# A change to a kernel

A Trainium2 kernel in Tile for eight cores. Each change is traced through the code before it is run; then its result is given, and at the end why.

## The inputs

From the reference program:

~~~python
D_MODEL = 1024
BATCH = 1
SEQ = 256
DEPTH = 1
D_MIX = D_MODEL
HEAD_DIM = 64
SB_HEADS = 8
SB_WIDTH = SB_HEADS * HEAD_DIM
SG_HEADS = 8
SG_WIDTH = SG_HEADS * HEAD_DIM
D_IN = 3 * SB_WIDTH + 2 * SG_WIDTH
CHUNK = 128
Q_BLOCK = 128
N_GROUPS = 4
EXPERTS_PER_GROUP = 8
TOP_K = 2
D_EXPERT = 512
EPS = 1e-6
D_CONV = D_MODEL
CONV_A_WIDTH = 31
D_RNN = 1536
N_RNN_HEADS = 16
RNN_HEAD_DIM = D_RNN // N_RNN_HEADS
CONV_B_WIDTH = 4
LRU_C = 8.0
D_FF = 4 * D_MODEL
SPLITS = (D_CONV, D_CONV, D_RNN, D_RNN, D_MODEL, D_MODEL)
D_IN_2 = sum(SPLITS)
_drawn_inputs = setup_float32
def setup_float32(seed=0):
    out = dict(first_inputs(seed))
    for name, value in second_inputs(seed + 1).items():
        if name != "x":
            out[name + "_2"] = value
    return out
def setup_float32(seed=0):
    import zlib
    import numpy as np
    out = dict(_drawn_inputs(seed))
    spreads = {}
    factors = {'sg_norm_g': 16.353,
     'b_spatial': 3.195,
     'sb_out_norm_g': 3.114,
     'sg_out_norm_g': 4.006,
     'b_router_group': 16.848,
     'b_router_expert': 22.877,
     'g_mix_2': 4.595,
     'conv_a_b_2': 14.82,
     'ln_g_2': 57.09,
     'ln_b_2': 54.663,
     'b_rg_a_2': 28.069,
     'b_rg_x_2': 51.592,
     'g_mlp_2': 10.375,
     'g_final_2': 23.217,
     'ffn_norm_g': 4.118,
     'b_in_2': 3.745,
     'conv_b_b_2': 3.859}
    for name, (base, spread) in spreads.items():
        noise = np.random.default_rng([zlib.crc32(name.encode()), seed]).standard_normal(out[name].shape)
        drawn = base * np.exp(spread * noise) if base else spread * noise
        out[name] = __import__('jax').numpy.asarray(drawn.astype(out[name].dtype))
    for name, factor in factors.items():
        out[name] = (out[name] * factor).astype(out[name].dtype)
    return out
def setup_inputs():
    return {k: jnp.asarray(v).astype(jnp.bfloat16) for k, v in setup_float32(0).items()}
~~~

## The kernel

This version passes the check below. Parts that the changes do not touch are left out, as marked.

~~~python
from concourse import mybir
import concourse.bass as bass
F32 = mybir.dt.float32
BF = mybir.dt.bfloat16
ACT = mybir.ActivationFunctionType
OP = mybir.AluOpType
AX = mybir.AxisListType
ALL = ("core_a", "core_b", "hbm")
GROUPS = [list(range(8))]
EPS = 1e-6
NEG = -1.0e30
CAP = 64
NPE = 23
def input_shard_spec():
    return {
        "w_spatial": (None, ALL, None, None),
        "b_spatial": (None, ALL, None),
        "sg_norm_g": (None, ALL),
        "sb_out_norm_g": (None, ALL),
        "sg_out_norm_g": (None, ALL),
        "w_out": (None, None, ALL),
        "w_router_group": (None, ALL, None),
# ... lines 23 to 46 left out
class InOrder:
    def __init__(self, tc, eng):
        self.tc, self.eng = tc, eng
    def __getattr__(self, name):
        call = getattr(self.eng, name)
        def pinned(*args, **kwargs):
            return self.tc.keep_in_program_order(call(*args, **kwargs))
        return pinned
def kernel(tc, ins, outs):
# ... lines 56 to 61 left out
    V, S, G, T = InOrder(tc, nc.vector), InOrder(tc, nc.scalar), nc.gpsimd, nc.tensor
    TO, GO = InOrder(tc, nc.tensor), InOrder(tc, nc.gpsimd)
    from contextlib import ExitStack
    with ExitStack() as st:
        P = st.enter_context(tc.sbuf_pool(name="keep", bufs=1))
        PS = st.enter_context(tc.psum_pool(name="psp", bufs=8))
        g1 = tc.sbuf_pool(name="blk1", bufs=1)
        P1 = g1.__enter__()
        cur = [P1]
        KEEP = set("vt vtc vth gfgm w3 hb hrb sp4 nsp4 wg0 wu0 wm1 wm2 va vb_ vc vd nsp hT w2i wrg wa2 wb2 wo2 gfin ones_f ident_f ident mhalf ones_b selr selr_f selq selq_f invc ninvc dga dgb".split())
        TAGS = dict(wg0="wk1", wm1="wk1", wu0="wk2", wm2="wk2", th0="th", th1="th", th2="th", th3="th", ysb="t4c", xgt="t4a2", xT="t4a2", win="t5a", whi="t5b", ev1="t8", x_sb="t4a", hs="t4a", xhi="t4b", snd="t5a", xlo="t4c", rcv="t5b", snd2="s4b", rcv2="s4c", ofin="s4a",
                    tr="q2a", a2="q2b", hl="q2c", fin="q2a")
        def sb(shape, dt=F32, name=None):
            pool = P if name in KEEP else cur[0]
            if name in TAGS:
                return pool.tile(shape, dt, name=name, tag=TAGS[name])
            return pool.tile(shape, dt, name=name)
        def ps(name, shape=None, dt=F32):
            return PS.tile(shape or [128, 512], dt, name=name, tag="bank")
        SY, SC = nc.sync, nc.scalar
        x_sb = sb([128, 2, 1024], BF, "x_sb")
        ag = sb([8, 128], BF, "ag")
        SC.dma_start(out=ag[:], in_=ins["attn_norm_g"][0].rearrange("(r c) -> r c", c=128))
        vt = sb([32, 128], BF, "vt")
        vb_ = sb([32, 128], BF, "vb_")
        va = sb([16, 128], BF, "va")
        for t_ in (vt, vb_, va):
            V.memset(t_[:], 0.0)
        SC.dma_start(out=vt[0:31, :], in_=ins["conv_a_w_2"][0])
        SC.dma_start(out=vt[31:32, :], in_=ins["conv_a_b_2"])
        for i in range(2):
            SY.dma_start(out=x_sb[:, i, :], in_=ins["x"][0, i * 128:(i + 1) * 128, :])
        win = sb([128, 8, 5, 64], BF, "win")
        win_v = ins["w_in"][0].rearrange("(k p) c -> p k c", p=128)
        for j, off in enumerate((1024, 2048, 0, 1536, 512)):
            SY.dma_start(out=win[:, :, j, :], in_=win_v[:, :, bass.ds(pid_sp * 64 + off, 64)])
        va1 = sb([9, 128], BF, "va1")
# ... lines 99 to 139 left out
        w2i = sb([128, 8, 896], BF, "w2i")
        w2i_v = ins["w_in_2"][0].rearrange("(k p) c -> p k c", p=128)
        for dst, off, wdt in ((0, 0, 128), (128, 1024, 128), (256, 2048, 192), (448, 3584, 192), (640, 5120, 128), (768, 6144, 128)):
            SY.dma_start(out=w2i[:, :, dst:dst + wdt], in_=w2i_v[:, :, bass.ds(pid_sp * wdt + off, wdt)])
        wrg = sb([96, 2, 2, 96], BF, "wrg")
        SY.dma_start(out=wrg[:, 0], in_=ins["w_rg_a_2"][0].rearrange("h i j -> i h j"))
        SY.dma_start(out=wrg[:, 1], in_=ins["w_rg_x_2"][0].rearrange("h i j -> i h j"))
        wa2 = sb([128, 8, 128], BF, "wa2")
        SY.dma_start(out=wa2[:], in_=ins["w_a_out_2"][0].rearrange("(k p) c -> p k c", p=128))
        wb2 = sb([96, 16, 128], BF, "wb2")
        wo2 = sb([128, 8, 128], BF, "wo2")
        gfin = sb([128, 256], BF, "gfin")
        for q in range(4):
            SY.dma_start(out=gfin[32 * q:32 * q + 32, :], in_=ins["g_final_2"][256 * q:256 * q + 256].partition_broadcast(32))
        ones_f = sb([128, 128], F32, "ones_f")
        G.memset(ones_f[:], 1.0)
        ident_f = sb([128, 128], F32, "ident_f")
        G.affine_select(out=ident_f[:], in_=ones_f[:], pattern=[[-1, 128]], compare_op=OP.is_equal, fill=0.0, base=0, channel_multiplier=1)
        ident = sb([128, 128], BF, "ident")
        G.affine_select(out=ident[:], in_=ones_f[:], pattern=[[-1, 128]], compare_op=OP.is_equal, fill=0.0, base=0, channel_multiplier=1)
# ... lines 160 to 164 left out
        G.affine_select(out=negu[:], in_=negones[:], pattern=[[-1, 128]], compare_op=OP.is_ge, fill=0.0, base=0, channel_multiplier=1)
        maskb = sb([128, 128], BF, "maskb")
        G.affine_select(out=maskb[:], in_=zeros_f[:], pattern=[[1, 128]], compare_op=OP.is_gt, fill=NEG, base=0, channel_multiplier=-1)
        su = sb([128, 128], BF, "su")
        G.affine_select(out=su[:], in_=ones_f[:], pattern=[[1, 128]], compare_op=OP.is_gt, fill=0.0, base=0, channel_multiplier=-1)
        ones_b = sb([128, 128], BF, "ones_b")
# ... lines 171 to 175 left out
        mhalf = sb([128, 4], F32, "mhalf")
# ... lines 177 to 179 left out
        invc = sb([128, 1], F32, "invc")
        V.memset(invc[:], 1.0 / 1024)
        ninvc = sb([128, 1], F32, "ninvc")
        V.memset(ninvc[:], -1.0 / 1024)
        def rsqrt(dst, src, scale, eps=EPS):
            n = src.shape[-1]
            if scale == 1.0:
                V.tensor_scalar(dst, src, eps, None, op0=OP.add)
            else:
                V.tensor_scalar(dst, src, scale, eps, op0=OP.mult, op1=OP.add)
            G.tensor_tensor(dst, dst, mhalf[0:src.shape[0], 0:n], op=OP.pow)
        def warm(src, n=6):
            p = ps("warm")
            w = src.shape[-1]
            for _ in range(n):
                TO.matmul(p[:, 0:w], ident[:], src, start=True, stop=True, skip_group_check=True)
# ... lines 196 to 201 left out
        V.tensor_copy(agb[:], pag[:])
        def bcast_rows(col2, name, eng=T):
            p = ps("p_" + name)
            for i in range(2):
                eng.matmul(p[:, i * 128:(i + 1) * 128], col2[:, i:i + 1].to_broadcast([128, 128]), ident_f[:], start=True, stop=True)
            return p
# ... lines 208 to 230 left out
        pk = ps("pk", [64, 256])
        def proj_v(w, n):
            for i in range(2):
                for k in range(8):
                    TO.matmul(pvv[i][:], xT[:, k, i * 128:(i + 1) * 128], w[:, k, 0:2, :], start=n == 0 and k == 0, stop=n == 1 and k == 7)
        def proj_t(dst, lo, hi, w, n):
            for k in range(8):
                TO.matmul(dst[:], w[:, k, lo:hi, :], xT[:, k, :], start=n == 0 and k == 0, stop=n == 1 and k == 7)
# ... lines 239 to 253 left out
        with tc.collective(replica_groups=GROUPS, shared_outs=[ev0[:]], sems=1) as cc:
            cc.remote_dma_broadcast_einops(ev0[:], ssv[:], remote_sem=cc.sems[0], repeat="R p f -> S p R f")
            cc.wait_inc(cc.sems[0], 16, acquire=[ev0[:]])
        rxb = sb([128, 256], F32, "rxb")
        V.tensor_copy(rxb[:], p_rx[:, 0:256])
# ... lines 259 to 276 left out
        G.affine_select(out=wT[:], in_=wT0[:], pattern=[[1, 128]], compare_op=OP.is_ge, fill=0.0, base=0, channel_multiplier=-1)
        pvt = ps("pvt", [128, 32], BF)
        T.transpose(pvt[:], vt[:], ident[0:32, 0:32])
        vtc = sb([128, 32], F32, "vtc")
# ... lines 281 to 320 left out
        psb = ps("psb")
        TO.matmul(psb[0:64, 0:256], v_t[:, 0, :], a0[:], start=True, stop=False, skip_group_check=True)
        TO.matmul(psb[0:64, 128:256], v_t[:, 1, :], a1[:], start=False, stop=True, skip_group_check=True)
        S.activation(msq[64:128, :], mix[64:128, :], ACT.Square)
        for r0, src in ((64, mix[64:128, :]), (0, psb[0:64, 0:256])):
            r = slice(r0, r0 + 64)
            if r0 == 0:
                S.activation(msq[r, :], src, ACT.Square)
            V.tensor_scalar(pay1b[r, 0:256], src, v1c[r, 8:9], None, op0=OP.mult)
            V.scalar_tensor_tensor(pay1b[r, 256:512], src, v1c[r, 8:9], pay1b[r, 0:256], op0=OP.mult, op1=OP.subtract)
        pss = ps("pss", [128, 2, 2])
        for i in range(2):
            TO.matmul(pss[:, i, :], msq[:, i * 128:(i + 1) * 128], sel2[:], start=True, stop=True)
        V.tensor_copy(pay1[:, 256:260], pss[:].rearrange("p a b -> p (a b)"))
        warm(pay1b[:, 0:512], 6)
        ev1 = sb([128, 8, 260], F32, "ev1")
        with tc.collective(replica_groups=GROUPS, shared_outs=[ev1[:]], sems=1) as cc:
            cc.remote_dma_broadcast_einops(ev1[:], pay1[:], remote_sem=cc.sems[0], repeat="R p f -> S p R f")
            cc.wait_inc(cc.sems[0], 16, acquire=[ev1[:]])
        vth = sb([128, 32], F32, "vth")
        V.tensor_scalar(vth[:], vtc[:], 0.5, None, op0=OP.mult)
        dga = sb([128, NPE, 128], BF, "dga")
        def diag_a(lo, hi):
            for j in range(lo, hi):
                V.tensor_scalar(dga[:, j, :], ident[:], vth[:, j:j + 1], None, op0=OP.mult)
        pvb = ps("pvb", [96, 32], BF)
        T.transpose(pvb[:], vb_[:, 0:96], ident[0:32, 0:32])
        vd = sb([96, 32], F32, "vd")
        V.tensor_copy(vd[:], pvb[:])
        nsp = sb([96, 2], F32, "nsp")
        S.activation(nsp[:], vd[:, 14:16], ACT.Softplus, scale=-1.0)
        hrb = sb([96, 4], F32, "hrb")
        G.tensor_scalar(hrb[:], vd[:, 10:14], 0.5, 1.0, op0=OP.mult, op1=OP.mult)
        sp4 = sb([96, 2], F32, "sp4")
        G.tensor_scalar(sp4[:], nsp[:], 4.0, 1.0, op0=OP.mult, op1=OP.mult)
        nsp4 = sb([96, 2], F32, "nsp4")
        G.tensor_scalar(nsp4[:], nsp[:], -4.0, 1.0, op0=OP.mult, op1=OP.mult)
        fgo = sb([128, 1], F32, "fgo")
        V.tensor_copy(fgo[:], v1c[:, bass.ds(pid_dv, 1)])
        wr = sb([128, 36], F32, "wr")
        V.tensor_scalar(wr[:], wr_bf[:], fgo[:], None, op0=OP.mult)
        diag_a(0, 4)
        ss1 = sb([128, 4], F32, "ss1")
# ... lines 364 to 370 left out
        for i in range(2):
            n = 0
            for r in range(8):
                for hl in range(2):
                    c0 = hl * 256 + i * 128
                    T.matmul(pos_b[i][:], ev1b[0:64, r, c0:c0 + 128], wo1[0:64, r, :], start=n == 0, stop=n == 15)
                    T.matmul(pos_g[i][:], ev1b[64:128, r, c0:c0 + 128], wo1[64:128, r, :], start=n == 0, stop=n == 15)
# ... lines 378 to 380 left out
        for i in range(2):
            V.scalar_tensor_tensor(h_own[:, i, :], pos_g[i][:], rs1[:, 2 * i + 1:2 * i + 2], h_own[:, i, :], op0=OP.mult, op1=OP.add)
        hT = sb([128, 256], F32, "hT")
        for i in range(2):
            pht = ps(f"pht{i}", [128, 128])
            T.transpose(pht[:], h_own[:, i, :], ident_f[:])
            V.tensor_copy(hT[:, i * 128:(i + 1) * 128], pht[:])
        plg = ps("plg", [128, 2, 36])
        for i in range(2):
            T.matmul(plg[:, i, :], hT[:, i * 128:(i + 1) * 128], wr[:], start=True, stop=True)
        pay2 = sb([128, 202], F32, "pay2")
        pay2b = pay2[:, 0:128].bitcast(BF)
# ... lines 393 to 398 left out
        with tc.collective(replica_groups=GROUPS, shared_outs=[ev2[:]], sems=1) as cc:
            cc.remote_dma_broadcast_einops(ev2[:], pay2[:], remote_sem=cc.sems[0], repeat="R p f -> S p R f")
            cc.wait_inc(cc.sems[0], 16, acquire=[ev2[:]])
        diag_a(4, 17)
        warm(dga[:, 12:16, :].rearrange("p j c -> p (j c)"), 6)
        dgb = sb([96, 8, 96], BF, "dgb")
# ... lines 405 to 416 left out
        L = sb([128, 2, 36], F32, "L")
# ... lines 418 to 501 left out
                vc = sb([128, 16], F32, "vc")
                V.tensor_copy(vc[:], pv[:])
                gfgm = sb([128, 1], F32, "gfgm")
                G.tensor_tensor(gfgm[:], vc[:, 0:1], vc[:, 1:2], op=OP.mult)
                w3 = sb([128, 2], F32, "w3")
# ... lines 507 to 509 left out
                hb = sb([128, 8], F32, "hb")
# ... lines 511 to 513 left out
                selr = sb([128, 2, 2, 16], BF, "selr")
                V.memset(selr[:], 0.0)
                selr_f = sb([128, 16], F32, "selr_f")
# ... lines 517 to 519 left out
                selq = sb([128, 4, 32], F32, "selq")
                selq_f = sb([128, 32], F32, "selq_f")
# ... lines 522 to 525 left out
        wm1 = sb([128, 8, 512], BF, "wm1")
        wm2 = sb([128, 4, 1024], BF, "wm2")
        for q in range(2):
            for i in range(2):
                T.transpose(pst[:, q, i * 128:(i + 1) * 128], selw[:, i, 2 * q:2 * q + 2, :].rearrange("p e c -> p (e c)"), ident[:])
        S.copy(selT[:], pst[:])
        ysb = sb([128, 2, 1024], BF, "ysb")
        snd = sb([128, 8, 256], BF, "snd")
        def down(q, hf):
            py = ps(f"py{q}{hf}")
            for f in range(4):
                for e in range(2):
                    TO.matmul(py[64 * e:64 * e + 64, :], hte[:, 2 * q + e, f, :], wd[:, 2 * q + e, f, hf * 512:(hf + 1) * 512],
                              start=f == 0, stop=f == 3, tile_position=(0, 64 * e), skip_group_check=True)
            if hf == q:
                S.copy(ysb[:, q, hf * 512:(hf + 1) * 512], py[:])
            else:
                V.tensor_copy(ysb[:, q, hf * 512:(hf + 1) * 512], py[:])
        def scatter(j):
            pm = [ps(f"pm{j}{q}", [128, 256]) for q in range(2)]
            for q in range(2):
                for sl_ in range(2):
                    TO.matmul(pm[q][:], ysb[:, sl_, (2 * j + q) * 128:(2 * j + q + 1) * 128], selT[:, sl_, :], start=sl_ == 0, stop=sl_ == 1)
            V.tensor_copy(snd[:, 2 * j, :], pm[0][:])
            S.copy(snd[:, 2 * j + 1, :], pm[1][:])
        down(0, 0)
        down(1, 0)
        down(0, 1)
        scatter(0)
        down(1, 1)
        scatter(1)
        scatter(2)
        scatter(3)
        rcv = sb([128, 8, 256], BF, "rcv")
        warm(snd[:, 6:8, :].rearrange("p a b -> p (a b)"), 6)
        with tc.collective(replica_groups=GROUPS, shared_outs=[rcv[:]], sems=1) as cc:
            cc.remote_dma_broadcast_einops(rcv[:], snd[:], remote_sem=cc.sems[0], rearrange="R p S f -> S p R f")
            cc.wait_inc(cc.sems[0], 16, acquire=[rcv[:]])
        pmo = ps("pmo", [128, 256])
        for r in range(8):
            T.matmul(pmo[:], ident[:], rcv[:, r, :], start=r == 0, stop=r == 7)
        V.tensor_tensor(hT[:], hT[:], pmo[:], op=OP.add)
        g1.__exit__(None, None, None)
        cur[0] = st.enter_context(tc.sbuf_pool(name="blk2", bufs=1, reuse_waits="tile"))
        up = sb([128, 286], BF, "up")
        G.memset(up[:, 0:30], 0.0)
        xbp = sb([96, 2, 259], BF, "xbp")
        G.memset(xbp[:, :, 0:3], 0.0)
        pay3 = sb([128, 132], F32, "pay3")
        pay3b = pay3[:, 0:128].bitcast(BF)
        sq1 = sb([128, 256], F32, "sq1")
        S.activation(sq1[:], hT[:], ACT.Square)
        V.tensor_scalar(pay3b, hT[:], gfgm[:], None, op0=OP.mult)
        pst3 = ps("pst3", [128, 2, 2])
        for i in range(2):
            T.matmul(pst3[:, i, :], sq1[:, i * 128:(i + 1) * 128], w3[:], start=True, stop=True)
        V.tensor_copy(pay3[:, 128:132], pst3[:].rearrange("p i w -> p (i w)"))
        ev3 = sb([128, 8, 132], F32, "ev3")
        warm(pay3b, 12)
        with tc.collective(replica_groups=GROUPS, shared_outs=[ev3[:]], sems=1) as cc:
            cc.remote_dma_broadcast_einops(ev3[:], pay3[:], remote_sem=cc.sems[0], repeat="R p f -> S p R f")
            cc.wait_inc(cc.sems[0], 16, acquire=[ev3[:]])
        ev3b = ev3[:].bitcast(BF)
        def zmm(c0, m, name, out_=None, eng=T):
            p = ps(name, [m, 256])[:] if out_ is None else out_
            for k in range(8):
                eng.matmul(p, w2i[:, k, c0:c0 + m], ev3b[:, k, 0:256], start=k == 0, stop=k == 7)
            return p
        def zscale(p, m, name):
            t = sb([m, 256], F32, name)
            V.tensor_tensor(t[:], p, cb[0:m, :], op=OP.mult)
            return t
        pva = zmm(0, 128, "pva")
        s3 = sb([128, 2, 2], F32, "s3")
        V.tensor_reduce(s3[:].rearrange("p i w -> p (i w)"), ev3[:, :, 128:132].rearrange("p r f -> p f r"), axis=AX.X, op=OP.add)
        r2 = sb([128, 2], F32, "r2")
        rsqrt(r2[:], s3[:, :, 1], 1.0, EPS * EPS)
        p_c = bcast_rows(r2[:], "c")
        cb = sb([128, 256], F32, "cb")
        V.tensor_copy(cb[:], p_c[:, 0:256])
        pga = zmm(128, 128, "pga")
        pxb = ps("pxb", [96, 2, 256])
        for h in range(2):
            zmm(256 + 96 * h, 96, None, pxb[:, h, :])
        zga = zscale(pga, 128, "zga")
        S.activation(zga[:], zga[:], ACT.Tanh, scale=0.5, bias=hb[:, 0:1])
        zva = zscale(pva, 128, "zva")
        V.tensor_scalar(zva[:], zva[:], vc[:, 5:6], None, op0=OP.add)
        V.scalar_tensor_tensor(up[:, 30:286], zga[:], 1.0, zva[:], op0=OP.add, op1=OP.mult)
        zxb = sb([96, 2, 256], F32, "zxb")
        V.tensor_tensor(zxb[:], pxb[:], cb[0:96, :].unsqueeze(1).to_broadcast([96, 2, 256]), op=OP.mult)
        for h in range(2):
            S.activation(xbp[:, h, 3:259], zxb[:, h, :], ACT.Identity, bias=vd[:, 16 + h:17 + h])
        for t_ in (wb2, wo2):
            V.memset(t_[:, :, 0:1], 0.0)
        V.memset(wm1[:, 0:4, 0:1], 0.0)
        SY.dma_start(out=wb2[:], in_=ins["w_b_out_2"][0].rearrange("(k p) c -> p k c", p=96))
        SY.dma_start(out=wo2[:], in_=ins["w_o_2"][0].rearrange("(k p) c -> p k c", p=128))
        wm1_v = ins["w_1_2"][0].rearrange("(k p) c -> p k c", p=128)
        for k in range(0, 4, 2):
            SY.dma_start(out=wm1[:, k:k + 2, :], in_=wm1_v[:, k:k + 2, :])
        pca = ps("pca", [128, 256])
        def conv_a(lo, hi):
            for j in range(lo, hi):
                T.matmul(pca[:], dga[:, j, :], up[:, j:j + 256], start=j == 0, stop=j == NPE - 1, skip_group_check=True)
        cva = sb([128, 256], F32, "cva")
        V.tensor_scalar(cva[:], up[:, NPE:NPE + 256], vth[:, NPE:NPE + 1], vtc[:, 31:32], op0=OP.mult, op1=OP.add)
        for j in range(NPE + 1, 31):
            V.scalar_tensor_tensor(cva[:], up[:, j:j + 256], vth[:, j:j + 1], cva[:], op0=OP.mult, op1=OP.add)
        conv_a(0, 8)
        pcb = [ps(f"pcb{h}", [96, 256]) for h in range(2)]
        vlr = sb([96, 2, 256], F32, "vlr")
        vlb = sb([96, 2, 256], BF, "vlb")
        for h in range(2):
            for j in range(4):
                T.matmul(pcb[h][:], dgb[:, 2 * j + h, :], xbp[:, h, j:j + 256], start=j == 0, stop=j == 3)
            S.activation(vlb[:, h, :], pcb[h][:], ACT.Identity, bias=vd[:, 8 + h:9 + h])
            V.tensor_scalar(vlr[:, h, :], pcb[h][:], vd[:, 8 + h:9 + h], 0.5, op0=OP.add, op1=OP.mult)
        conv_a(8, 16)
        tr = sb([96, 2, 256], F32, "tr")
        ti = sb([96, 2, 256], F32, "ti")
        prg = [ps(f"prg{h}", [96, 2, 256]) for h in range(2)]
        for h in range(2):
            for w_ in range(2):
                T.matmul(prg[h][:, w_, :], wrg[:, w_, h, :], vlb[:, h, :], start=True, stop=True)
        conv_a(16, NPE)
        ala = sb([96, 2, 256], F32, "ala")
        mlt = sb([96, 2, 256], F32, "mlt")
        a2 = sb([96, 2, 256], F32, "a2")
        for h in range(2):
            S.activation(tr[:, h, :], prg[h][:, 0, :], ACT.Tanh, scale=0.5, bias=hrb[:, h:h + 1])
            S.activation(ala[:, h, :], tr[:, h, :], ACT.Exp, scale=nsp4[:, h:h + 1], bias=nsp4[:, h:h + 1])
            S.activation(mlt[:, h, :], tr[:, h, :], ACT.Tanh, scale=sp4[:, h:h + 1], bias=sp4[:, h:h + 1])
            S.activation(ti[:, h, :], prg[h][:, 1, :], ACT.Tanh, scale=0.5, bias=hrb[:, 2 + h:3 + h])
            GO.tensor_tensor(a2[:, h, :], ala[:, h, :], ala[:, h, :], op=OP.mult)
        uc = sb([128, 2, 256], F32, "uc")
        V.tensor_tensor(uc[:, 0, :], pca[:], cva[:], op=OP.add)
        V.tensor_tensor(uc[:, 1, :], uc[:, 0, :], uc[:, 0, :], op=OP.mult)
        pst4 = ps("pst4", [128, 6])
        for w_ in range(2):
            for i in range(2):
                T.matmul(pst4[:, 2 * w_ + i:2 * w_ + i + 1], uc[:, w_, i * 128:(i + 1) * 128], invc[:], start=True, stop=True)
        for i in range(2):
            TO.matmul(pst4[:, 4 + i:5 + i], uc[:, 0, i * 128:(i + 1) * 128], ninvc[:], start=True, stop=True)
        pay4 = sb([128, 6], F32, "pay4")
        V.tensor_copy(pay4[:], pst4[:])
        ev4 = sb([128, 8, 6], F32, "ev4")
        with tc.collective(replica_groups=GROUPS, shared_outs=[ev4[:]], sems=1) as cc:
            cc.remote_dma_broadcast_einops(ev4[:], pay4[:], remote_sem=cc.sems[0], repeat="R p f -> S p R f")
            cc.wait_inc(cc.sems[0], 16, acquire=[ev4[:]])
        for h in range(2):
            V.scalar_tensor_tensor(mlt[:, h, :], a2[:, h, :], 1.0, mlt[:, h, :], op0=OP.add, op1=OP.mult)
        S.activation(mlt[:], mlt[:], ACT.Sqrt)
        for h in range(2):
            V.scalar_tensor_tensor(ti[:, h, :], ti[:, h, :], 1.0, vlr[:, h, :], op0=OP.add, op1=OP.mult)
        pgb = ps("pgb", [96, 2, 256])
        for h in range(2):
            zmm(448 + 96 * h, 96, None, pgb[:, h, :], TO)
        psab = [zmm(640 + 128 * w_, 128, f"psab{w_}", None, TO) for w_ in range(2)]
        s4 = sb([128, 6], F32, "s4")
        V.tensor_reduce(s4[:], ev4[:].rearrange("p r f -> p f r"), axis=AX.X, op=OP.add)
        V.memset(wm1[:, 4:8, 0:1], 0.0)
        for k in range(4, 8, 2):
            SY.dma_start(out=wm1[:, k:k + 2, :], in_=wm1_v[:, k:k + 2, :])
        mr = sb([128, 4], F32, "mr")
        m2_ = sb([128, 2], F32, "m2_")
        for i in range(2):
            V.scalar_tensor_tensor(m2_[:, i:i + 1], s4[:, i:i + 1], s4[:, 4 + i:5 + i], s4[:, 2 + i:3 + i], op0=OP.mult, op1=OP.add)
        V.tensor_scalar(m2_[:], m2_[:], 0.0, EPS, op0=OP.max, op1=OP.add)
        G.tensor_tensor(mr[:, 2:4], m2_[:], mhalf[:, 0:2], op=OP.pow)
        r1 = sb([128, 2], F32, "r1")
        GO.tensor_scalar(r1[:], s3[:, :, 0], EPS, 1.0, op0=OP.add, op1=OP.mult)
        GO.tensor_tensor(r1[:], r1[:], mhalf[:, 0:2], op=OP.pow)
        V.memset(mlt[:, :, 0:1], 1.0)
        V.tensor_tensor(ti[:], ti[:], mlt[:], op=OP.mult)
        p_rs = bcast_rows(mr[:, 2:4], "rs")
        V.tensor_tensor(mr[:, 0:2], s4[:, 0:2], mr[:, 2:4], op=OP.mult)
        p_mu = bcast_rows(mr[:, 0:2], "mu")
        gx = sb([96, 2, 256], F32, "gx")
        V.tensor_tensor(gx[:], pgb[:], cb[0:96, :].unsqueeze(1).to_broadcast([96, 2, 256]), op=OP.mult)
        p_r1 = bcast_rows(r1[:], "r1")
        gg = sb([96, 2, 256], F32, "gg")
        for h in range(2):
            S.activation(gg[:, h, :], gx[:, h, :], ACT.Gelu_apprx_tanh, bias=vd[:, 18 + h:19 + h])
        hl = sb([96, 2, 256], F32, "hl")
        pay5 = sb([96, 2, 256], BF, "pay5")
        un = sb([128, 256], F32, "un")
        V.tensor_tensor(un[:], uc[:, 0, :], p_rs[:, 0:256], op=OP.mult)
        V.tensor_tensor(un[:], un[:], p_mu[:, 0:256], op=OP.subtract)
        V.tensor_scalar(un[:], un[:], hb[:, 3:4], hb[:, 4:5], op0=OP.mult, op1=OP.add)
        ut = sb([128, 256], F32, "ut")
        S.activation(ut[:], un[:], ACT.Tanh)
        V.tensor_tensor_scan(hl[:, 0, :], ala[:, 0, :], ti[:, 0, :], 0.0, op0=OP.mult, op1=OP.add)
        us = sb([128, 256], BF, "us")
        V.scalar_tensor_tensor(us[:], ut[:], 1.0, un[:], op0=OP.add, op1=OP.mult)
        V.tensor_tensor_scan(hl[:, 1, :], ala[:, 1, :], ti[:, 1, :], 0.0, op0=OP.mult, op1=OP.add)
        for h in range(2):
            V.tensor_tensor(pay5[:, h, :], hl[:, h, :], gg[:, h, :], op=OP.mult)
        evu = sb([128, 8, 256], BF, "evu")
        ev5 = sb([96, 8, 2, 256], BF, "ev5")
        with tc.collective(replica_groups=GROUPS, shared_outs=[evu[:], ev5[:]], sems=2) as cc:
            cc.remote_dma_broadcast_einops(evu[:], us[:], remote_sem=cc.sems[0], repeat="R p f -> S p R f")
            cc.remote_dma_broadcast_einops(ev5[:].rearrange("p r h f -> p r (h f)"), pay5[:].rearrange("p h f -> p (h f)"),
                                           remote_sem=cc.sems[1], repeat="R p f -> S p R f")
            cc.wait_inc(cc.sems[0], 16, acquire=[evu[:]])
            cc.wait_inc(cc.sems[1], 16, acquire=[ev5[:]])
        gates = [zscale(psab[w_], 128, f"zsab{w_}") for w_ in range(2)]
        for w_ in range(2):
            S.activation(gates[w_][:], gates[w_][:], ACT.Tanh, scale=0.5, bias=hb[:, 1 + w_:2 + w_])
        yg = sb([128, 256], F32, "yg")
        V.scalar_tensor_tensor(yg[:], hT[:], vc[:, 0:1], p_r1[:, 0:256], op0=OP.mult, op1=OP.mult)
        warm(us[:], 9)
        pya = ps("pya", [128, 256])
        for k in range(8):
            T.matmul(pya[:], wa2[:, k, :], evu[:, k, :], start=k == 0, stop=k == 7)
        V.scalar_tensor_tensor(gates[0][:], gates[0][:], 1.0, pya[:], op0=OP.add, op1=OP.mult)
        V.memset(wm2[:, :, 0:1], 0.0)
        wm2_v = ins["w_2_2"][0].rearrange("(k p) c -> p k c", p=128)
        for k in range(4):
            SY.dma_start(out=wm2[:, k, :], in_=wm2_v[:, k, :])
        warm(evu[:, 0:2, :].rearrange("p r f -> p (r f)"), 4)
        pyb = ps("pyb", [128, 256])
        for n in range(16):
            T.matmul(pyb[:], wb2[:, n, :], ev5[:, n // 2, n % 2, :], start=n == 0, stop=n == 15)
        warm(evu[:, 0:2, :].rearrange("p r f -> p (r f)"), 3)
        V.scalar_tensor_tensor(gates[1][:], gates[1][:], 1.0, pyb[:], op0=OP.add, op1=OP.mult)
        pay6 = sb([128, 256], BF, "pay6")
        V.tensor_tensor(pay6[:], gates[1][:], gates[0][:], op=OP.add)
        ev6 = sb([128, 8, 256], BF, "ev6")
        warm(pay6[:], 12)
        with tc.collective(replica_groups=GROUPS, shared_outs=[ev6[:]], sems=1) as cc:
            cc.remote_dma_broadcast_einops(ev6[:], pay6[:], remote_sem=cc.sems[0], repeat="R p f -> S p R f")
            cc.wait_inc(cc.sems[0], 16, acquire=[ev6[:]])
        pxo = ps("pxo", [128, 256])
        for k in range(8):
            T.matmul(pxo[:], wo2[:, k, :], ev6[:, k, :], start=k == 0, stop=k == 7)
        x2 = sb([128, 256], F32, "x2")
        V.scalar_tensor_tensor(x2[:], pxo[:], 0.5, yg[:], op0=OP.mult, op1=OP.add)
        pay7 = sb([128, 256], BF, "pay7")
        V.tensor_scalar(pay7[:], x2[:], vc[:, 2:3], None, op0=OP.mult)
        src_t = lambda ap: ap.rearrange("p (S i a) -> p S i a", i=2, a=16)
        dst_t = lambda ap: ap.rearrange("p (i S a) -> p S i a", i=2, a=16)
# ... lines 768 to 772 left out
        for i in range(2):
            T.matmul(pst7[:, i:i + 1], sq7[:, i * 128:(i + 1) * 128], invc[:], start=True, stop=True)
        pay7s = sb([128, 2], F32, "pay7s")
        V.tensor_copy(pay7s[:], pst7[:])
        ev7 = sb([128, 8, 256], BF, "ev7")
        ev7s = sb([128, 8, 2], F32, "ev7s")
        evx = sb([128, 8, 32], BF, "evx")
        warm(pay7[:], 12)
        with tc.collective(replica_groups=GROUPS, shared_outs=[ev7[:], ev7s[:], evx[:]], sems=3) as cc:
            cc.remote_dma_broadcast_einops(ev7[:], pay7[:], remote_sem=cc.sems[0], repeat="R p f -> S p R f")
            cc.remote_dma_broadcast_einops(ev7s[:], pay7s[:], remote_sem=cc.sems[1], repeat="R p f -> S p R f")
            cc.remote_dma_broadcast_einops(evx[:], x2b[:], remote_sem=cc.sems[2], rearrange="R p S f -> S p R f")
            cc.wait_inc(cc.sems[0], 16, acquire=[ev7[:]])
            cc.wait_inc(cc.sems[1], 16, acquire=[ev7s[:]])
            cc.wait_inc(cc.sems[2], 16, acquire=[evx[:]])
        f_sb = sb([128, 4, 256], BF, "f_sb")
        fr = sb([128, 4, 256], F32, "fr")
# ... lines 790 to 810 left out
        with tc.collective(replica_groups=GROUPS, shared_outs=[rcv2[:]], sems=1) as cc:
            cc.remote_dma_broadcast_einops(rcv2[:], snd2[:], remote_sem=cc.sems[0], rearrange="R (S a) i c -> S (R a) i c")
            cc.wait_inc(cc.sems[0], 16, acquire=[rcv2[:]])
        pf = ps("pf", [128, 256])
        for r in range(8):
# ... lines 816 to 832 left out
        with tc.collective(replica_groups=GROUPS, shared_outs=[ofin[:]], sems=1) as cc:
            cc.remote_dma_broadcast_einops(ofin[:], fin[:], remote_sem=cc.sems[0], repeat="R p f -> S p R f")
            cc.wait_inc(cc.sems[0], 16, acquire=[ofin[:]])
        for q in range(4):
            (SY if q % 2 else SC).dma_start(out=out[0, :, 256 * q:256 * q + 256].rearrange("(R a) c -> a R c", R=8),
                                            in_=ofin[32 * q:32 * q + 32, :, :])
~~~

## The check

Each version is built for the chip and then run in the instruction-level simulator with its race detector on. The run must end, and the outputs must be finite and agree with the reference within bounds. A version can fail by a data race, a semaphore race, a deadlock, NaN or inf, wrong values, a read of memory that it has not written, or a refusal by the build. The simulator fills memory that was never written with NaN and refuses most reads of bytes that still belong to an earlier tile. Tile gives a tile its slot at its first write; tiles of one tag take their slots in the order in which the code first writes them, while other ready work may be reordered; a deadlock over slots is found when the kernel is built.

## Change 1, to the kernel above

~~~diff
--- before.py
+++ after.py
@@ -68,7 +68,7 @@
         g1 = tc.sbuf_pool(name="blk1", bufs=1)
         P1 = g1.__enter__()
         cur = [P1]
-        KEEP = set("vt vtc vth gfgm w3 hb hrb sp4 nsp4 wg0 wu0 wm1 wm2 va vb_ vc vd nsp hT w2i wrg wa2 wb2 wo2 gfin ones_f ident_f ident mhalf ones_b selr selr_f selq selq_f invc ninvc dga dgb".split())
+        KEEP = set("vt vtc vth gfgm w3 hb hrb nsp2 wg0 wu0 wm1 wm2 va vb_ vc vd nsp hT w2i wrg wa2 wb2 wo2 gfin ones_f ident_f ident mhalf ones_b selr selr_f selq selq_f invc ninvc dga dgb".split())
         TAGS = dict(wg0="wk1", wm1="wk1", wu0="wk2", wm2="wk2", th0="th", th1="th", th2="th", th3="th", ysb="t4c", xgt="t4a2", xT="t4a2", win="t5a", whi="t5b", ev1="t8", x_sb="t4a", hs="t4a", xhi="t4b", snd="t5a", xlo="t4c", rcv="t5b", snd2="s4b", rcv2="s4c", ofin="s4a",
                     tr="q2a", a2="q2b", hl="q2c", fin="q2a")
         def sb(shape, dt=F32, name=None):
@@ -351,10 +351,8 @@
         S.activation(nsp[:], vd[:, 14:16], ACT.Softplus, scale=-1.0)
         hrb = sb([96, 4], F32, "hrb")
         G.tensor_scalar(hrb[:], vd[:, 10:14], 0.5, 1.0, op0=OP.mult, op1=OP.mult)
-        sp4 = sb([96, 2], F32, "sp4")
-        G.tensor_scalar(sp4[:], nsp[:], 4.0, 1.0, op0=OP.mult, op1=OP.mult)
-        nsp4 = sb([96, 2], F32, "nsp4")
-        G.tensor_scalar(nsp4[:], nsp[:], -4.0, 1.0, op0=OP.mult, op1=OP.mult)
+        nsp2 = sb([96, 2], F32, "nsp2")
+        G.tensor_scalar(nsp2[:], nsp[:], -2.0, 1.0, op0=OP.mult, op1=OP.mult)
         fgo = sb([128, 1], F32, "fgo")
         V.tensor_copy(fgo[:], v1c[:, bass.ds(pid_dv, 1)])
         wr = sb([128, 36], F32, "wr")
@@ -557,7 +555,7 @@
         scatter(2)
         scatter(3)
         rcv = sb([128, 8, 256], BF, "rcv")
-        warm(snd[:, 6:8, :].rearrange("p a b -> p (a b)"), 6)
+        warm(snd[:, 6:8, :].rearrange("p a b -> p (a b)"), 21)
         with tc.collective(replica_groups=GROUPS, shared_outs=[rcv[:]], sems=1) as cc:
             cc.remote_dma_broadcast_einops(rcv[:], snd[:], remote_sem=cc.sems[0], rearrange="R p S f -> S p R f")
             cc.wait_inc(cc.sems[0], 16, acquire=[rcv[:]])
@@ -565,6 +563,7 @@
         for r in range(8):
             T.matmul(pmo[:], ident[:], rcv[:, r, :], start=r == 0, stop=r == 7)
         V.tensor_tensor(hT[:], hT[:], pmo[:], op=OP.add)
+        warm(rcv[:, 6:8, :].rearrange("p a b -> p (a b)"), 6)
         g1.__exit__(None, None, None)
         cur[0] = st.enter_context(tc.sbuf_pool(name="blk2", bufs=1, reuse_waits="tile"))
         up = sb([128, 286], BF, "up")
@@ -575,13 +574,15 @@
         pay3b = pay3[:, 0:128].bitcast(BF)
         sq1 = sb([128, 256], F32, "sq1")
         S.activation(sq1[:], hT[:], ACT.Square)
+        tld = sb([96, 2], F32, "tld")
+        S.activation(tld[:], nsp2[:], ACT.Gelu_apprx_tanh)
         V.tensor_scalar(pay3b, hT[:], gfgm[:], None, op0=OP.mult)
         pst3 = ps("pst3", [128, 2, 2])
         for i in range(2):
             T.matmul(pst3[:, i, :], sq1[:, i * 128:(i + 1) * 128], w3[:], start=True, stop=True)
         V.tensor_copy(pay3[:, 128:132], pst3[:].rearrange("p i w -> p (i w)"))
         ev3 = sb([128, 8, 132], F32, "ev3")
-        warm(pay3b, 12)
+        warm(pay3b, 23)
         with tc.collective(replica_groups=GROUPS, shared_outs=[ev3[:]], sems=1) as cc:
             cc.remote_dma_broadcast_einops(ev3[:], pay3[:], remote_sem=cc.sems[0], repeat="R p f -> S p R f")
             cc.wait_inc(cc.sems[0], 16, acquire=[ev3[:]])
@@ -600,6 +601,7 @@
         V.tensor_reduce(s3[:].rearrange("p i w -> p (i w)"), ev3[:, :, 128:132].rearrange("p r f -> p f r"), axis=AX.X, op=OP.add)
         r2 = sb([128, 2], F32, "r2")
         rsqrt(r2[:], s3[:, :, 1], 1.0, EPS * EPS)
+        r1 = sb([128, 2], F32, "r1")
         p_c = bcast_rows(r2[:], "c")
         cb = sb([128, 256], F32, "cb")
         V.tensor_copy(cb[:], p_c[:, 0:256])
@@ -607,13 +609,16 @@
         pxb = ps("pxb", [96, 2, 256])
         for h in range(2):
             zmm(256 + 96 * h, 96, None, pxb[:, h, :])
+        GO.tensor_scalar(r1[:], s3[:, :, 0], EPS, 1.0, op0=OP.add, op1=OP.mult)
+        GO.tensor_tensor(r1[:], r1[:], mhalf[:, 0:2], op=OP.pow)
+        zva = zscale(pva, 128, "zva")
+        V.tensor_scalar(zva[:], zva[:], vc[:, 5:6], None, op0=OP.add)
         zga = zscale(pga, 128, "zga")
         S.activation(zga[:], zga[:], ACT.Tanh, scale=0.5, bias=hb[:, 0:1])
-        zva = zscale(pva, 128, "zva")
-        V.tensor_scalar(zva[:], zva[:], vc[:, 5:6], None, op0=OP.add)
+        zxb = sb([96, 2, 256], F32, "zxb")
+        V.tensor_tensor(zxb[:, 0, :], pxb[:, 0, :], cb[0:96, :], op=OP.mult)
         V.scalar_tensor_tensor(up[:, 30:286], zga[:], 1.0, zva[:], op0=OP.add, op1=OP.mult)
-        zxb = sb([96, 2, 256], F32, "zxb")
-        V.tensor_tensor(zxb[:], pxb[:], cb[0:96, :].unsqueeze(1).to_broadcast([96, 2, 256]), op=OP.mult)
+        V.tensor_tensor(zxb[:, 1, :], pxb[:, 1, :], cb[0:96, :], op=OP.mult)
         for h in range(2):
             S.activation(xbp[:, h, 3:259], zxb[:, h, :], ACT.Identity, bias=vd[:, 16 + h:17 + h])
         for t_ in (wb2, wo2):
@@ -627,7 +632,7 @@
         pca = ps("pca", [128, 256])
         def conv_a(lo, hi):
             for j in range(lo, hi):
-                T.matmul(pca[:], dga[:, j, :], up[:, j:j + 256], start=j == 0, stop=j == NPE - 1, skip_group_check=True)
+                TO.matmul(pca[:], dga[:, j, :], up[:, j:j + 256], start=j == 0, stop=j == NPE - 1, skip_group_check=True)
         cva = sb([128, 256], F32, "cva")
         V.tensor_scalar(cva[:], up[:, NPE:NPE + 256], vth[:, NPE:NPE + 1], vtc[:, 31:32], op0=OP.mult, op1=OP.add)
         for j in range(NPE + 1, 31):
@@ -638,115 +643,115 @@
         vlb = sb([96, 2, 256], BF, "vlb")
         for h in range(2):
             for j in range(4):
-                T.matmul(pcb[h][:], dgb[:, 2 * j + h, :], xbp[:, h, j:j + 256], start=j == 0, stop=j == 3)
+                TO.matmul(pcb[h][:], dgb[:, 2 * j + h, :], xbp[:, h, j:j + 256], start=j == 0, stop=j == 3)
             S.activation(vlb[:, h, :], pcb[h][:], ACT.Identity, bias=vd[:, 8 + h:9 + h])
-            V.tensor_scalar(vlr[:, h, :], pcb[h][:], vd[:, 8 + h:9 + h], 0.5, op0=OP.add, op1=OP.mult)
-        conv_a(8, 16)
-        tr = sb([96, 2, 256], F32, "tr")
-        ti = sb([96, 2, 256], F32, "ti")
+        S.activation(vlr[:, 0, :], pcb[0][:], ACT.Identity, bias=vd[:, 8:9])
+        conv_a(8, 14)
         prg = [ps(f"prg{h}", [96, 2, 256]) for h in range(2)]
         for h in range(2):
             for w_ in range(2):
-                T.matmul(prg[h][:, w_, :], wrg[:, w_, h, :], vlb[:, h, :], start=True, stop=True)
-        conv_a(16, NPE)
+                TO.matmul(prg[h][:, w_, :], wrg[:, w_, h, :], vlb[:, h, :], start=True, stop=True)
+        conv_a(14, NPE)
+        tr = sb([96, 2, 256], F32, "tr")
+        ti = sb([96, 2, 256], F32, "ti")
+        ty = sb([96, 2, 256], F32, "ty")
+        nd = sb([96, 2, 256], F32, "nd")
+        vn = sb([96, 2, 256], F32, "vn")
+        sq = sb([96, 2, 256], F32, "sq")
         ala = sb([96, 2, 256], F32, "ala")
-        mlt = sb([96, 2, 256], F32, "mlt")
-        a2 = sb([96, 2, 256], F32, "a2")
         for h in range(2):
+            if h:
+                S.activation(vlr[:, 1, :], pcb[1][:], ACT.Identity, bias=vd[:, 9:10])
             S.activation(tr[:, h, :], prg[h][:, 0, :], ACT.Tanh, scale=0.5, bias=hrb[:, h:h + 1])
-            S.activation(ala[:, h, :], tr[:, h, :], ACT.Exp, scale=nsp4[:, h:h + 1], bias=nsp4[:, h:h + 1])
-            S.activation(mlt[:, h, :], tr[:, h, :], ACT.Tanh, scale=sp4[:, h:h + 1], bias=sp4[:, h:h + 1])
+            S.activation(ty[:, h, :], tr[:, h, :], ACT.Tanh, scale=nsp2[:, h:h + 1], bias=nsp2[:, h:h + 1])
             S.activation(ti[:, h, :], prg[h][:, 1, :], ACT.Tanh, scale=0.5, bias=hrb[:, 2 + h:3 + h])
-            GO.tensor_tensor(a2[:, h, :], ala[:, h, :], ala[:, h, :], op=OP.mult)
+            GO.tensor_scalar(nd[:, h, :], ty[:, h, :], -1.0, 1.0, op0=OP.mult, op1=OP.add)
+            GO.tensor_tensor(vn[:, h, :], vlr[:, h, :], nd[:, h, :], op=OP.divide)
+        S.activation(sq[:], ty[:], ACT.Sqrt, scale=-1.0)
         uc = sb([128, 2, 256], F32, "uc")
         V.tensor_tensor(uc[:, 0, :], pca[:], cva[:], op=OP.add)
         V.tensor_tensor(uc[:, 1, :], uc[:, 0, :], uc[:, 0, :], op=OP.mult)
-        pst4 = ps("pst4", [128, 6])
+        pgb = ps("pgb", [96, 2, 256])
+        zmm(448, 96, None, pgb[:, 0, :], TO)
+        pst4 = ps("pst4", [128, 4])
         for w_ in range(2):
             for i in range(2):
-                T.matmul(pst4[:, 2 * w_ + i:2 * w_ + i + 1], uc[:, w_, i * 128:(i + 1) * 128], invc[:], start=True, stop=True)
-        for i in range(2):
-            TO.matmul(pst4[:, 4 + i:5 + i], uc[:, 0, i * 128:(i + 1) * 128], ninvc[:], start=True, stop=True)
-        pay4 = sb([128, 6], F32, "pay4")
+                TO.matmul(pst4[:, 2 * w_ + i:2 * w_ + i + 1], uc[:, w_, i * 128:(i + 1) * 128], invc[:], start=True, stop=True)
+        for h in range(2):
+            V.scalar_tensor_tensor(ala[:, h, :], ty[:, h, :], 1.0, nd[:, h, :], op0=OP.add, op1=OP.divide)
+        pay4 = sb([128, 4], F32, "pay4")
         V.tensor_copy(pay4[:], pst4[:])
-        ev4 = sb([128, 8, 6], F32, "ev4")
+        ev4 = sb([128, 8, 4], F32, "ev4")
         with tc.collective(replica_groups=GROUPS, shared_outs=[ev4[:]], sems=1) as cc:
             cc.remote_dma_broadcast_einops(ev4[:], pay4[:], remote_sem=cc.sems[0], repeat="R p f -> S p R f")
             cc.wait_inc(cc.sems[0], 16, acquire=[ev4[:]])
+        zmm(448 + 96, 96, None, pgb[:, 1, :], TO)
+        p_r1 = bcast_rows(r1[:], "r1", TO)
+        psab = [zmm(640 + 128 * w_, 128, f"psab{w_}", None, TO) for w_ in range(2)]
         for h in range(2):
-            V.scalar_tensor_tensor(mlt[:, h, :], a2[:, h, :], 1.0, mlt[:, h, :], op0=OP.add, op1=OP.mult)
-        S.activation(mlt[:], mlt[:], ACT.Sqrt)
-        for h in range(2):
-            V.scalar_tensor_tensor(ti[:, h, :], ti[:, h, :], 1.0, vlr[:, h, :], op0=OP.add, op1=OP.mult)
-        pgb = ps("pgb", [96, 2, 256])
-        for h in range(2):
-            zmm(448 + 96 * h, 96, None, pgb[:, h, :], TO)
-        psab = [zmm(640 + 128 * w_, 128, f"psab{w_}", None, TO) for w_ in range(2)]
-        s4 = sb([128, 6], F32, "s4")
+            V.scalar_tensor_tensor(ti[:, h, :], ti[:, h, :], 1.0, vn[:, h, :], op0=OP.add, op1=OP.mult)
+        V.tensor_scalar(sq[:, :, 0:1], nd[:, :, 0:1], 0.5, None, op0=OP.mult)
+        gx = sb([96, 2, 256], F32, "gx")
+        V.tensor_tensor(gx[:], pgb[:], cb[0:96, :].unsqueeze(1).to_broadcast([96, 2, 256]), op=OP.mult)
+        s4 = sb([128, 4], F32, "s4")
         V.tensor_reduce(s4[:], ev4[:].rearrange("p r f -> p f r"), axis=AX.X, op=OP.add)
         V.memset(wm1[:, 4:8, 0:1], 0.0)
         for k in range(4, 8, 2):
             SY.dma_start(out=wm1[:, k:k + 2, :], in_=wm1_v[:, k:k + 2, :])
-        mr = sb([128, 4], F32, "mr")
+        p_mu = bcast_rows(s4[:, 0:2], "mu", TO)
         m2_ = sb([128, 2], F32, "m2_")
-        for i in range(2):
-            V.scalar_tensor_tensor(m2_[:, i:i + 1], s4[:, i:i + 1], s4[:, 4 + i:5 + i], s4[:, 2 + i:3 + i], op0=OP.mult, op1=OP.add)
+        V.scalar_tensor_tensor(m2_[:], s4[:, 0:2], -1.0, s4[:, 0:2], op0=OP.mult, op1=OP.mult)
+        V.tensor_tensor(m2_[:], m2_[:], s4[:, 2:4], op=OP.add)
         V.tensor_scalar(m2_[:], m2_[:], 0.0, EPS, op0=OP.max, op1=OP.add)
-        G.tensor_tensor(mr[:, 2:4], m2_[:], mhalf[:, 0:2], op=OP.pow)
-        r1 = sb([128, 2], F32, "r1")
-        GO.tensor_scalar(r1[:], s3[:, :, 0], EPS, 1.0, op0=OP.add, op1=OP.mult)
-        GO.tensor_tensor(r1[:], r1[:], mhalf[:, 0:2], op=OP.pow)
-        V.memset(mlt[:, :, 0:1], 1.0)
-        V.tensor_tensor(ti[:], ti[:], mlt[:], op=OP.mult)
-        p_rs = bcast_rows(mr[:, 2:4], "rs")
-        V.tensor_tensor(mr[:, 0:2], s4[:, 0:2], mr[:, 2:4], op=OP.mult)
-        p_mu = bcast_rows(mr[:, 0:2], "mu")
-        gx = sb([96, 2, 256], F32, "gx")
-        V.tensor_tensor(gx[:], pgb[:], cb[0:96, :].unsqueeze(1).to_broadcast([96, 2, 256]), op=OP.mult)
-        p_r1 = bcast_rows(r1[:], "r1")
+        mr = sb([128, 2], F32, "mr")
+        GO.tensor_tensor(mr[:], m2_[:], mhalf[:, 0:2], op=OP.pow)
+        p_rs = bcast_rows(mr[:], "rs", TO)
+        V.tensor_tensor(ti[:], ti[:], sq[:], op=OP.mult)
+        un = sb([128, 256], F32, "un")
+        V.tensor_tensor(un[:], uc[:, 0, :], p_mu[:, 0:256], op=OP.subtract)
         gg = sb([96, 2, 256], F32, "gg")
         for h in range(2):
             S.activation(gg[:, h, :], gx[:, h, :], ACT.Gelu_apprx_tanh, bias=vd[:, 18 + h:19 + h])
         hl = sb([96, 2, 256], F32, "hl")
-        pay5 = sb([96, 2, 256], BF, "pay5")
-        un = sb([128, 256], F32, "un")
-        V.tensor_tensor(un[:], uc[:, 0, :], p_rs[:, 0:256], op=OP.mult)
-        V.tensor_tensor(un[:], un[:], p_mu[:, 0:256], op=OP.subtract)
-        V.tensor_scalar(un[:], un[:], hb[:, 3:4], hb[:, 4:5], op0=OP.mult, op1=OP.add)
+        pay5 = [sb([96, 256], BF, f"pay5{h}") for h in range(2)]
+        V.tensor_tensor_scan(hl[:, 0, :], ala[:, 0, :], ti[:, 0, :], 0.0, op0=OP.mult, op1=OP.add)
+        V.scalar_tensor_tensor(un[:], un[:], hb[:, 3:4], p_rs[:, 0:256], op0=OP.mult, op1=OP.mult)
         ut = sb([128, 256], F32, "ut")
-        S.activation(ut[:], un[:], ACT.Tanh)
-        V.tensor_tensor_scan(hl[:, 0, :], ala[:, 0, :], ti[:, 0, :], 0.0, op0=OP.mult, op1=OP.add)
+        S.activation(ut[:], un[:], ACT.Tanh, bias=hb[:, 4:5])
+        V.tensor_scalar(un[:], un[:], hb[:, 4:5], None, op0=OP.add)
+        V.tensor_tensor(pay5[0][:], hl[:, 0, :], gg[:, 0, :], op=OP.mult)
         us = sb([128, 256], BF, "us")
         V.scalar_tensor_tensor(us[:], ut[:], 1.0, un[:], op0=OP.add, op1=OP.mult)
         V.tensor_tensor_scan(hl[:, 1, :], ala[:, 1, :], ti[:, 1, :], 0.0, op0=OP.mult, op1=OP.add)
-        for h in range(2):
-            V.tensor_tensor(pay5[:, h, :], hl[:, h, :], gg[:, h, :], op=OP.mult)
+        V.tensor_tensor(pay5[1][:], hl[:, 1, :], gg[:, 1, :], op=OP.mult)
         evu = sb([128, 8, 256], BF, "evu")
-        ev5 = sb([96, 8, 2, 256], BF, "ev5")
-        with tc.collective(replica_groups=GROUPS, shared_outs=[evu[:], ev5[:]], sems=2) as cc:
-            cc.remote_dma_broadcast_einops(evu[:], us[:], remote_sem=cc.sems[0], repeat="R p f -> S p R f")
-            cc.remote_dma_broadcast_einops(ev5[:].rearrange("p r h f -> p r (h f)"), pay5[:].rearrange("p h f -> p (h f)"),
-                                           remote_sem=cc.sems[1], repeat="R p f -> S p R f")
-            cc.wait_inc(cc.sems[0], 16, acquire=[evu[:]])
-            cc.wait_inc(cc.sems[1], 16, acquire=[ev5[:]])
+        ev5 = [sb([96, 8, 256], BF, f"ev5{h}") for h in range(2)]
+        with tc.collective(replica_groups=GROUPS, shared_outs=[evu[:], ev5[0][:], ev5[1][:]], sems=3) as cc:
+            for n, (dst, src) in enumerate(((ev5[0], pay5[0]), (evu, us), (ev5[1], pay5[1]))):
+                cc.remote_dma_broadcast_einops(dst[:], src[:], remote_sem=cc.sems[n], repeat="R p f -> S p R f")
+            for n, dst in enumerate((ev5[0], evu, ev5[1])):
+                cc.wait_inc(cc.sems[n], 16, acquire=[dst[:]])
         gates = [zscale(psab[w_], 128, f"zsab{w_}") for w_ in range(2)]
         for w_ in range(2):
             S.activation(gates[w_][:], gates[w_][:], ACT.Tanh, scale=0.5, bias=hb[:, 1 + w_:2 + w_])
         yg = sb([128, 256], F32, "yg")
         V.scalar_tensor_tensor(yg[:], hT[:], vc[:, 0:1], p_r1[:, 0:256], op0=OP.mult, op1=OP.mult)
-        warm(us[:], 9)
+        warm(up[:, 30:286], 10)
+        pyb = ps("pyb", [128, 256])
+        def out_b(h):
+            for n in range(8):
+                TO.matmul(pyb[:], wb2[:, 2 * n + h, :], ev5[h][:, n, :], start=h == 0 and n == 0, stop=h == 1 and n == 7)
+        out_b(0)
+        warm(us[:], 6)
         pya = ps("pya", [128, 256])
         for k in range(8):
-            T.matmul(pya[:], wa2[:, k, :], evu[:, k, :], start=k == 0, stop=k == 7)
+            TO.matmul(pya[:], wa2[:, k, :], evu[:, k, :], start=k == 0, stop=k == 7)
         V.scalar_tensor_tensor(gates[0][:], gates[0][:], 1.0, pya[:], op0=OP.add, op1=OP.mult)
         V.memset(wm2[:, :, 0:1], 0.0)
         wm2_v = ins["w_2_2"][0].rearrange("(k p) c -> p k c", p=128)
         for k in range(4):
             SY.dma_start(out=wm2[:, k, :], in_=wm2_v[:, k, :])
-        warm(evu[:, 0:2, :].rearrange("p r f -> p (r f)"), 4)
-        pyb = ps("pyb", [128, 256])
-        for n in range(16):
-            T.matmul(pyb[:], wb2[:, n, :], ev5[:, n // 2, n % 2, :], start=n == 0, stop=n == 15)
+        out_b(1)
         warm(evu[:, 0:2, :].rearrange("p r f -> p (r f)"), 3)
         V.scalar_tensor_tensor(gates[1][:], gates[1][:], 1.0, pyb[:], op0=OP.add, op1=OP.mult)
         pay6 = sb([128, 256], BF, "pay6")
~~~

### Trace

1. The diff, in order.
 - KEEP: `sp4`, `nsp4` leave and `nsp2` [96,2] enters; `nsp2 = -2*nsp`, written on GpSimd.
 - `warm(snd...)` 6 to 21; new `warm(rcv[:, 6:8, :]...)` before the blk1 exit; `warm(pay3b)` 12 to 23.
 - New `tld` [96,2] in blk2, a Gelu of `nsp2`.
 - `r1` moved up; `zva` ahead of `zga`; `zxb` split by head.
 - `conv_a`, `pcb`, `prg`, `pst4`, `pya`, `pyb` matmuls become `TO`; conv cut at 14, not 16.
 - New `ty`, `nd`, `vn`, `sq`, each [96,2,256] F32; `mlt` and `a2` go; `vlr` moves to ScalarE.
 - `pgb` filled in two halves, around the ev4 exchange; `pst4`, `pay4`, `ev4`, `s4` 6 columns to 4.
 - Layer norm refactored; `mr` [128,2]; `p_mu` from `s4`.
 - `pay5`, `ev5` become two tiles each; one collective with three semaphores; `out_b(h)`.

2. Does the new recurrence algebra equal the old? Put u = 4*nsp*(1+tr). Old: `ala` = exp(-u); `mlt` = tanh(u), then (a²+1)*tanh(u) = 1-a², then the root. New: `ty` = tanh(-2*nsp*(1+tr)) = -t with t = tanh(u/2). `nd` = 1-ty = 1+t. `ala` = (ty+1)/nd = (1-t)/(1+t) = exp(-u), which agrees.
 Also 1-a² = 4t/(1+t)², so its root is 2*sqrt(t)/nd. Old `vlr` carried a factor 0.5; the new one does not. New product: (ti+1)*(v/nd)*sqrt(t), equal to (ti+1)*0.5*v*2*sqrt(t)/nd. Equal.

3. Token 0: the old code set `mlt[:, :, 0:1]` to 1, giving 0.5*v*(ti+1). The new code writes `sq[:, :, 0:1]` = 0.5*nd, and v/nd*0.5*nd = 0.5*v. It is issued after `S.activation(sq[:], ...)` in program order, so Tile keeps the write-after-write, and `ti*sq` follows it on VectorE. Closed.

4. Can the root see a negative number, or a division see zero? `nsp` is a softplus, so it is at least 0 and `nsp2` at most 0. `tr` is a Tanh within [-1,1], so nsp2*tr+nsp2 is at most 0; saturation at tr = -1 gives 0. Then `ty` is in [-1,0], and `scale=-1.0` hands Sqrt a value in [0,1]. `nd` is in [1,2]. At ty = -1, `ala` = 0/2. No NaN arises. For t near 1 the absolute error in `ala` is of fp32 epsilon size.

5. Layer norm: `pst4` index 2*w_+i gives columns 0,1 the mean parts and 2,3 the square parts, each times 1/1024. After the sum over 8 cores `s4[:, 0:2]` is the mean. `m2_` = (s4*-1)*s4, then plus `s4[:, 2:4]`: the variance, then max 0 plus EPS and power -0.5. Old: (uc*rs - mu*rs)*g + b. New: (uc-mu)*g*rs; Tanh takes `bias=hb[:, 4:5]`, and the next VectorE line adds the same bias. `ut` reads `un` before that add; the write-after-read is between engines and Tile tracks it. Equal. The dropped `ninvc` columns have no reader among the printed lines.

6. `out_b`: old term n used `wb2[:, n]` with `ev5[:, n//2, n%2]`, so core n//2 and head n%2. New first trip h=0, n=0: wb2 0, core 0; middle h=0, n=4: wb2 8, core 4; last h=1, n=7: wb2 15, core 7. All 16 pairs are met once. Start falls only on (0,0), stop only on (1,7).
 Does anything between clear `pyb`? `warm(us[:], 6)` and `pya` are other PSUM tiles, and two live tiles never share a bank. The Trainium skill's PSUM page confines a first matmul's clearing to its own 2 KiB bank, so `pyb` keeps its bits.

7. `pgb`: the second half starts with `start=True` in the same bank after the first half has stopped. By that same page only bits are cleared, and the first half is not accumulated again, so its data stays. `gx` reads after both halves.

8. Is there a slot deadlock over the 8 "bank" slots? After `pxb` come pca, pcb0, pcb1, prg0, prg1, pgb: six. `pst4` needs `uc`, whose write reads `pca`. The pcb tiles fall free through ScalarE `vlb` and `vlr`, the prg tiles through `tr` and `ti`; none of these waits on a later TensorE instruction. Next p_r1, psab0, psab1, p_mu, p_rs.
 The long holders are p_r1 and both psab (until `yg` and `gates`), with pgb, p_mu, p_rs: six in all, seven with pst4. At the later warm, pyb and pya the live ones are p_r1, two psab, pyb, pya and a warm: six. VectorE reaches `gates` without waiting for `out_b`. No cycle.

9. Do pinned engine orders form a cycle? ScalarE: vlb0, vlb1, vlr0, tr0, ty0, ti0, vlr1, tr1, ty1, ti1, sq. The `prg` matmuls need only `vlb`. GpSimd: nd0, vn0, nd1, vn1; vn1 needs vlr1. VectorE `ala` needs nd1, then `pay4` follows; the ev4 exchange depends on it. `p_mu` waits for `s4`, which comes after `gx`; `gx` needs the second pgb half, and that precedes `p_mu` on TensorE. `p_rs` waits for the GpSimd power, which needs `m2_`, itself after `s4` on VectorE. No arrow points backwards.

10. Is GpSimd given PSUM? `vn` reads `vlr` and `nd`, `nd` reads `ty`, all SBUF; `r1` reads `s3` and `mhalf`. VectorE: `un` with `p_rs` has one PSUM input and one SBUF input; each half of `zxb` has `pxb` in PSUM and `cb` in SBUF. Two 96-partition inputs both start at partition 0. Divide stands as op1 on VectorE and as a GpSimd op; the Trainium skill names the divide ALU ops for VectorE, and does not say for GpSimd.

11. The split `zxb[:, 0, :]` reads `pxb` while the second half of that bank could still be written? Both `zmm` calls precede it in the code, and bank-level tracking holds the read behind the writes of that tensor.

12. First reads. `tld` reads `nsp2`, kept in the long-lived pool and written before; nothing reads `tld`. `warm(rcv...)` reads rcv after its `wait_inc` acquire, with its slot still held before `g1.__exit__`. `warm(up[:, 30:286], 10)` reads 256 written columns, and no other tile takes `up`. `r1` reads `s3`, reduced earlier.

13. Exchange five: semaphore n carries one send and one wait of 16, over destinations ev50, evu, ev51, so no increment can satisfy another's wait. `out_b(0)` reads ev5[0], acquired on semaphore 0. Names `pay50` and `pay51` are distinct, so they do not share a slot.

14. Space: four 2 KiB tiles in, `mlt` and `a2` out, about +4 KiB per partition in blk2. The total cannot be formed from the printed lines.

15. Forecast: no fault found. The riskiest new access is column 0 of `sq`, written by VectorE over ScalarE's output with data from GpSimd; program order plus `V.tensor_tensor(ti[:], ti[:], sq[:], ...)` after it closes that. What is left is the legality of the GpSimd divide and the unseen space. The version is expected to pass.

Verdict before the run: it passes the check (chance of passing: 85 in 100).

### Result

The version was refused by the build.

~~~text
AssertionError: tensor_tensor on nc.gpsimd: divide with in0 dt.float32, in1 dt.float32 and out dt.float32 has no Pool-engine datapath: with a floating-point out the Pool engine runs only pow, or add, subtract and mult on floating-point inputs (neuron-cc: NCC_IBIR766 "the Pool engine only supports pow/add/subtract/mult for float TensorTensor", or NCC_IXCG966 / NCC_IXCG083 when in0 is a 32- or 64-bit integer); use nc.vector.tensor_tensor
~~~

## Why change 1 failed

Another version passed the same check. Against the failing version:

~~~diff
--- before.py
+++ after.py
@@ -666,7 +666,6 @@
             S.activation(ty[:, h, :], tr[:, h, :], ACT.Tanh, scale=nsp2[:, h:h + 1], bias=nsp2[:, h:h + 1])
             S.activation(ti[:, h, :], prg[h][:, 1, :], ACT.Tanh, scale=0.5, bias=hrb[:, 2 + h:3 + h])
             GO.tensor_scalar(nd[:, h, :], ty[:, h, :], -1.0, 1.0, op0=OP.mult, op1=OP.add)
-            GO.tensor_tensor(vn[:, h, :], vlr[:, h, :], nd[:, h, :], op=OP.divide)
         S.activation(sq[:], ty[:], ACT.Sqrt, scale=-1.0)
         uc = sb([128, 2, 256], F32, "uc")
         V.tensor_tensor(uc[:, 0, :], pca[:], cva[:], op=OP.add)
@@ -677,8 +676,10 @@
         for w_ in range(2):
             for i in range(2):
                 TO.matmul(pst4[:, 2 * w_ + i:2 * w_ + i + 1], uc[:, w_, i * 128:(i + 1) * 128], invc[:], start=True, stop=True)
+        rd = sb([96, 2, 256], F32, "rd")
         for h in range(2):
-            V.scalar_tensor_tensor(ala[:, h, :], ty[:, h, :], 1.0, nd[:, h, :], op0=OP.add, op1=OP.divide)
+            V.reciprocal(rd[:, h, :], nd[:, h, :])
+            GO.tensor_tensor(vn[:, h, :], vlr[:, h, :], rd[:, h, :], op=OP.mult)
         pay4 = sb([128, 4], F32, "pay4")
         V.tensor_copy(pay4[:], pst4[:])
         ev4 = sb([128, 8, 4], F32, "ev4")
@@ -688,6 +689,8 @@
         zmm(448 + 96, 96, None, pgb[:, 1, :], TO)
         p_r1 = bcast_rows(r1[:], "r1", TO)
         psab = [zmm(640 + 128 * w_, 128, f"psab{w_}", None, TO) for w_ in range(2)]
+        for h in range(2):
+            V.scalar_tensor_tensor(ala[:, h, :], ty[:, h, :], 1.0, rd[:, h, :], op0=OP.add, op1=OP.mult)
         for h in range(2):
             V.scalar_tensor_tensor(ti[:, h, :], ti[:, h, :], 1.0, vn[:, h, :], op0=OP.add, op1=OP.mult)
         V.tensor_scalar(sq[:, :, 0:1], nd[:, :, 0:1], 0.5, None, op0=OP.mult)
~~~

The cause is the new line `GO.tensor_tensor(vn[:, h, :], vlr[:, h, :], nd[:, h, :], op=OP.divide)`. `GO` is `InOrder(tc, nc.gpsimd)`, and `vlr`, `nd` and `vn` are all F32 tiles. That gives the message's engine, instruction, operator and three dtypes. The message prints no tile names, but the kernel before the change was built and passed, so its left-out lines hold no such call. This line is the only GpSimd divide that the change adds, and the repair removes it.

The deciding rule comes from the message: with a floating-point output, a Pool `tensor_tensor` runs only pow, or add, subtract and mult on floating-point inputs. Every other printed `tensor_tensor` on GpSimd uses mult or pow. The refusal comes at the build, so the values in the tiles play no part.

Hunk 1 deletes the call. Hunk 2 computes `V.reciprocal(rd[:, h, :], nd[:, h, :])` on VectorE and lets GpSimd do `vlr * rd` with `op=OP.mult`, which is in the allowed list. This cures the fault: the quotient is formed as a product, up to rounding. `nd` lies in [1,2], so the reciprocal is finite. Hunk 2 also takes away the VectorE `scalar_tensor_tensor` with `op1=OP.divide`. The message does not mention that form, and whether it would be accepted was not run.

On a chip. The build refuses this version, so no program exists and nothing reaches a chip.

The trace in hindsight. Step 10 went wrong. It checked that `vn` touches only SBUF and then passed over the operator: "Divide stands as op1 on VectorE and as a GpSimd op; the Trainium skill names the divide ALU ops for VectorE, and does not say for GpSimd." The operator's legality was left as a remaining risk; step 15 still found no fault and expected a pass, and the verdict put it at 85 in 100. The printed code gave a warning before the run: the GpSimd `tensor_tensor` calls use only `OP.mult` and `OP.pow`, so divide was a new operator on that engine. That signals an open legality question; the message supplies the rule itself.

The VectorE half of step 10 is weak too: the skill page shows divide stages inside `Reciprocal`, which does not establish divide as `op1` of `scalar_tensor_tensor`.

Step 13's "one send and one wait of 16" is loose: all eight senders add 2 each to a receiver's semaphore, and `cc.wait_inc` only declares the count for the acquired buffer. The algebra in steps 2 to 5 needs no correction.

To carry over. When a change gives GpSimd a floating-point `tensor_tensor` with an operator not used there before, check the operator itself as well as memory and dtype: by this build's message only pow, add, subtract and mult are accepted, so a divide is refused.
